# Ordering of Pool work around the half-tile zero fill in the expert stage

A Trainium2 kernel in raw Bass, reviewed for correctness before it was run.

## The reference

~~~python
import jax
import jax.numpy as jnp
from jax import lax
import numpy as np
D_MODEL = 1024
BATCH = 1
SEQ = 1024
DEPTH = 1
DEC_BATCH = 1
DEC_SEQ = 64
PAST_LEN = 128
CHUNK = 64
EPS = 1e-6
A_HEADS = 8
A_HEAD_DIM = 64
A_WIDTH = A_HEADS * A_HEAD_DIM
BAND_CHUNKS = 8
BAND_PAST = BAND_CHUNKS * CHUNK
BAND_LEN = BAND_PAST + CHUNK
REL_CLIP = 128
MASK_VALUE = -1e30
R_HEADS = 4
R_KEY_DIM = 128
R_VAL_DIM = 128
R_QK_WIDTH = R_HEADS * R_KEY_DIM
R_V_WIDTH = R_HEADS * R_VAL_DIM
ROPE_BASE = 10000.0
P_HEADS = 8
P_KEYS = 128
P_EXPERTS = P_KEYS * P_KEYS
P_QUERY_DIM = 256
P_HALF = P_QUERY_DIM // 2
P_TOPK = 16
P_TOKEN_BLOCK = 128
IN_SIZES = (A_WIDTH, A_WIDTH, A_WIDTH, R_QK_WIDTH, R_QK_WIDTH, R_V_WIDTH, R_V_WIDTH, D_MODEL, D_MODEL)
IN_WIDTH = sum(IN_SIZES)
kernel_name = "streaming_band_attn_retention_peer"
def rms_norm(x, g):
    xf = x.astype(jnp.float32)
    y = xf * lax.rsqrt(jnp.mean(xf * xf, axis=-1, keepdims=True) + EPS)
    return (y * g.astype(jnp.float32)).astype(x.dtype)
def rotary(x, pos):
    half = x.shape[-1] // 2
    inv = ROPE_BASE ** (-jnp.arange(half, dtype=jnp.float32) / half)
    ang = pos.astype(jnp.float32)[:, None] * inv[None, :]
    cos = jnp.cos(ang)[None, :, None, :]
    sin = jnp.sin(ang)[None, :, None, :]
    xf = x.astype(jnp.float32)
    x1, x2 = xf[..., :half], xf[..., half:]
    return jnp.concatenate([x1 * cos - x2 * sin, x1 * sin + x2 * cos], axis=-1).astype(x.dtype)
def mixer_inputs(h, pos, w_in, q_norm_g, k_norm_g):
    B, T, _ = h.shape
    z = h @ w_in
    offs = [int(o) for o in np.cumsum(IN_SIZES)[:-1]]
    qa, ka, va, qr, kr, vr, gr, gate_a, gate_r = jnp.split(z, offs, axis=-1)
    qa = rms_norm(qa.reshape(B, T, A_HEADS, A_HEAD_DIM), q_norm_g)
    ka = rms_norm(ka.reshape(B, T, A_HEADS, A_HEAD_DIM), k_norm_g)
    va = va.reshape(B, T, A_HEADS, A_HEAD_DIM)
    qr = rotary(qr.reshape(B, T, R_HEADS, R_KEY_DIM), pos)
    kr = rotary(kr.reshape(B, T, R_HEADS, R_KEY_DIM), pos) * (R_KEY_DIM ** -0.5)
    vr = vr.reshape(B, T, R_HEADS, R_VAL_DIM)
    return qa, ka, va, qr, kr, vr, gr, gate_a, gate_r
def band_attention(q, k, v, qpos, kpos, kvalid, rel_bias):
    s = jnp.einsum('bqhd,bkhd->bhqk', q, k).astype(jnp.float32) * (A_HEAD_DIM ** -0.5)
    rel = jnp.clip(qpos[:, None] - kpos[None, :], -REL_CLIP, REL_CLIP) + REL_CLIP
    s = s + rel_bias.astype(jnp.float32)[:, rel]
    s = jnp.where(kvalid[None, None, None, :], s, MASK_VALUE)
    p = jax.nn.softmax(s, axis=-1).astype(v.dtype)
    return jnp.einsum('bhqk,bkhd->bqhd', p, v)
def attention_prompt(q, k, v, rel_bias):
    B, S, H, Dh = q.shape
    nc = S // CHUNK
    kp = jnp.pad(k, ((0, 0), (BAND_PAST, 0), (0, 0), (0, 0)))
    vp = jnp.pad(v, ((0, 0), (BAND_PAST, 0), (0, 0), (0, 0)))
    qc = q.reshape(B, nc, CHUNK, H, Dh).swapaxes(0, 1)
    local_q = jnp.arange(CHUNK)
    local_k = jnp.arange(BAND_LEN) - BAND_PAST
    def one_chunk(args):
        c, qb = args
        start = c * CHUNK
        kb = lax.dynamic_slice_in_dim(kp, start, BAND_LEN, axis=1)
        vb = lax.dynamic_slice_in_dim(vp, start, BAND_LEN, axis=1)
        kvalid = (start + local_k) >= 0
        return band_attention(qb, kb, vb, local_q, local_k, kvalid, rel_bias)
    out = lax.map(one_chunk, (jnp.arange(nc), qc))
    return out.swapaxes(0, 1).reshape(B, S, H, Dh)
def retention_block(q, k, v, state):
    L = q.shape[1]
    dt = q.dtype
    log_gamma = jnp.log1p(-(2.0 ** (-5.0 - jnp.arange(R_HEADS, dtype=jnp.float32))))
    idx = jnp.arange(L, dtype=jnp.float32)
    diff = idx[:, None] - idx[None, :]
    decay = jnp.where(diff >= 0, jnp.exp(log_gamma[:, None, None] * jnp.maximum(diff, 0.0)), 0.0)
    inner = jnp.einsum('blhd,bmhd->bhlm', q, k) * decay.astype(dt)[None]
    o = jnp.einsum('bhlm,bmhe->blhe', inner, v)
    q_decay = jnp.exp(log_gamma[None, :] * (idx[:, None] + 1.0)).astype(dt)
    o = o + jnp.einsum('blhd,bhde->blhe', q, state) * q_decay[None, :, :, None]
    k_decay = jnp.exp(log_gamma[None, :] * (L - 1.0 - idx)[:, None]).astype(dt)
    state_decay = jnp.exp(log_gamma * L).astype(dt)
    new_state = state * state_decay[None, :, None, None] + jnp.einsum('blhd,lh,blhe->bhde', k, k_decay, v)
    return o, new_state
def retention_prompt(q, k, v):
    B, S, H, dk = q.shape
    nc = S // CHUNK
    def to_chunks(a):
        return a.reshape(B, nc, CHUNK, H, a.shape[-1]).swapaxes(0, 1)
    s0 = jnp.zeros((B, H, dk, v.shape[-1]), q.dtype)
    def step(s, qkv):
        o, s_new = retention_block(qkv[0], qkv[1], qkv[2], s)
        return s_new, o
    s_fin, o = lax.scan(step, s0, (to_chunks(q), to_chunks(k), to_chunks(v)))
    return o.swapaxes(0, 1).reshape(B, S, H, v.shape[-1]), s_fin
def peer(h, w_query, sub_keys, expert_u, expert_v):
    n = h.shape[0]
    nb = -(-n // P_TOKEN_BLOCK)
    hp = jnp.pad(h, ((0, nb * P_TOKEN_BLOCK - n), (0, 0))).reshape(nb, P_TOKEN_BLOCK, D_MODEL)
    def one_block(hb):
        t = hb.shape[0]
        qry = (hb @ w_query).reshape(t, P_HEADS, 2, P_HALF)
        s = jnp.einsum('thcd,hckd->thck', qry, sub_keys).astype(jnp.float32)
        top_s, top_i = lax.top_k(s, P_TOPK)
        cand_s = (top_s[:, :, 0, :, None] + top_s[:, :, 1, None, :]).reshape(t, P_HEADS, P_TOPK * P_TOPK)
        cand_i = (top_i[:, :, 0, :, None] * P_KEYS + top_i[:, :, 1, None, :]).reshape(t, P_HEADS, P_TOPK * P_TOPK)
        best_s, best_pos = lax.top_k(cand_s, P_TOPK)
        expert = jnp.take_along_axis(cand_i, best_pos, axis=-1)
        gate = jax.nn.softmax(best_s, axis=-1)
        a = jnp.einsum('td,thkd->thk', hb, expert_u[expert]).astype(jnp.float32)
        act = (jax.nn.gelu(a, approximate=False) * gate).astype(hb.dtype)
        return jnp.einsum('thk,thkd->td', act, expert_v[expert])
    out = lax.map(one_block, hp)
    return out.reshape(nb * P_TOKEN_BLOCK, D_MODEL)[:n]
def layer_forward(x, pos, attend, retain, p):
    (mix_g, w_in, q_g, k_g, rel_b, r_g, w_ba, w_br, w_o, ffn_g, w_q, s_keys, e_u, e_v) = p
    B, T, _ = x.shape
    h = rms_norm(x, mix_g)
    qa, ka, va, qr, kr, vr, gr, gate_a, gate_r = mixer_inputs(h, pos, w_in, q_g, k_g)
    oa, k_new, v_new = attend(qa, ka, va, rel_b)
    orr, s_new = retain(qr, kr, vr)
    branch_a = oa.reshape(B, T, A_WIDTH) @ w_ba
    branch_r = (rms_norm(orr, r_g).reshape(B, T, R_V_WIDTH) * jax.nn.silu(gr)) @ w_br
    merged = jax.nn.sigmoid(gate_a) * branch_a + jax.nn.sigmoid(gate_r) * branch_r
    x = x + merged @ w_o
    h2 = rms_norm(x, ffn_g).reshape(B * T, D_MODEL)
    x = x + peer(h2, w_q, s_keys, e_u, e_v).reshape(B, T, D_MODEL)
    return x, k_new, v_new, s_new
def setup_inputs(seed: int = 0) -> dict:
    key = jax.random.key(seed)
    ks = jax.random.split(key, 20)
    f32 = jnp.float32
    def nrm(k, shape, scale):
        return jax.random.normal(k, shape, f32) * scale
    rows = min(BAND_PAST, PAST_LEN)
    return {
        "x_prompt": nrm(ks[0], (BATCH, SEQ, D_MODEL), 1.0),
        "x_sample": nrm(ks[1], (DEC_BATCH, DEC_SEQ, D_MODEL), 1.0),
        "cache_attn_k": nrm(ks[2], (DEPTH, DEC_BATCH, rows, A_HEADS, A_HEAD_DIM), 1.0),
        "cache_attn_v": nrm(ks[3], (DEPTH, DEC_BATCH, rows, A_HEADS, A_HEAD_DIM), 1.0),
        "state_retention": nrm(ks[4], (DEPTH, DEC_BATCH, R_HEADS, R_KEY_DIM, R_VAL_DIM), 0.5),
        "mix_norm_g": 1.0 + nrm(ks[5], (DEPTH, D_MODEL), 0.02),
        "w_in": nrm(ks[6], (DEPTH, D_MODEL, IN_WIDTH), D_MODEL ** -0.5),
        "attn_q_norm_g": 1.0 + nrm(ks[7], (DEPTH, A_HEAD_DIM), 0.02),
        "attn_k_norm_g": 1.0 + nrm(ks[8], (DEPTH, A_HEAD_DIM), 0.02),
        "attn_rel_bias": nrm(ks[9], (DEPTH, A_HEADS, 2 * REL_CLIP + 1), 0.1),
        "ret_out_norm_g": 1.0 + nrm(ks[10], (DEPTH, R_HEADS, R_VAL_DIM), 0.02),
        "w_branch_attn": nrm(ks[11], (DEPTH, A_WIDTH, D_MODEL), A_WIDTH ** -0.5),
        "w_branch_ret": nrm(ks[12], (DEPTH, R_V_WIDTH, D_MODEL), R_V_WIDTH ** -0.5),
        "w_out": nrm(ks[13], (DEPTH, D_MODEL, D_MODEL), D_MODEL ** -0.5),
        "ffn_norm_g": 1.0 + nrm(ks[14], (DEPTH, D_MODEL), 0.02),
        "peer_w_query": nrm(ks[15], (DEPTH, D_MODEL, P_HEADS * P_QUERY_DIM), D_MODEL ** -0.5),
        "peer_sub_keys": nrm(ks[16], (DEPTH, P_HEADS, 2, P_KEYS, P_HALF), P_HALF ** -0.5),
        "peer_expert_u": nrm(ks[17], (DEPTH, P_EXPERTS, D_MODEL), D_MODEL ** -0.5),
        "peer_expert_v": nrm(ks[18], (DEPTH, P_EXPERTS, D_MODEL), P_HEADS ** -0.5),
    }
def reference(x_prompt, x_sample, cache_attn_k, cache_attn_v, state_retention,
              mix_norm_g, w_in, attn_q_norm_g, attn_k_norm_g, attn_rel_bias, ret_out_norm_g,
              w_branch_attn, w_branch_ret, w_out, ffn_norm_g, peer_w_query, peer_sub_keys,
              peer_expert_u, peer_expert_v):
    S = x_prompt.shape[1]
    T = x_sample.shape[1]
    pos_p = jnp.arange(S)
    pos_s = PAST_LEN + jnp.arange(T)
    keep_p = min(BAND_PAST, S)
    y_p, y_s = x_prompt, x_sample
    kp_l, vp_l, sp_l, ks_l, vs_l, ss_l = [], [], [], [], [], []
    for l in range(DEPTH):
        p = (mix_norm_g[l], w_in[l], attn_q_norm_g[l], attn_k_norm_g[l], attn_rel_bias[l],
             ret_out_norm_g[l], w_branch_attn[l], w_branch_ret[l], w_out[l], ffn_norm_g[l],
             peer_w_query[l], peer_sub_keys[l], peer_expert_u[l], peer_expert_v[l])
        def attend_prompt(q, k, v, rel_b):
            o = attention_prompt(q, k, v, rel_b)
            return o, k[:, S - keep_p:], v[:, S - keep_p:]
        def retain_prompt(q, k, v):
            return retention_prompt(q, k, v)
        ck, cv, cs = cache_attn_k[l], cache_attn_v[l], state_retention[l]
        def attend_sample(q, k, v, rel_b, ck=ck, cv=cv):
            r = ck.shape[1]
            kk = jnp.concatenate([ck, k], axis=1)
            vv = jnp.concatenate([cv, v], axis=1)
            qpos = jnp.arange(T)
            kpos = jnp.concatenate([jnp.arange(r) - r, jnp.arange(T)])
            kvalid = jnp.ones((r + T,), dtype=bool)
            return band_attention(q, kk, vv, qpos, kpos, kvalid, rel_b), k, v
        def retain_sample(q, k, v, cs=cs):
            return retention_block(q, k, v, cs)
        y_p, kp, vp, sp = layer_forward(y_p, pos_p, attend_prompt, retain_prompt, p)
        y_s, kn, vn, sn = layer_forward(y_s, pos_s, attend_sample, retain_sample, p)
        kp_l.append(kp); vp_l.append(vp); sp_l.append(sp)
        ks_l.append(kn); vs_l.append(vn); ss_l.append(sn)
    return (y_p, y_s, jnp.stack(kp_l), jnp.stack(vp_l), jnp.stack(sp_l),
            jnp.stack(ks_l), jnp.stack(vs_l), jnp.stack(ss_l))
_drawn_inputs = setup_inputs
def setup_inputs(seed=0):
    import zlib
    import numpy as np
    out = dict(_drawn_inputs(seed))
    spreads = {}
    factors = {'attn_q_norm_g': 8.0,
     'attn_k_norm_g': 2.981,
     'attn_rel_bias': 3.928,
     'ret_out_norm_g': 3.522,
     'cache_attn_k': 8.0,
     'cache_attn_v': 8.0,
     'ffn_norm_g': 3.274}
    for name, (base, spread) in spreads.items():
        noise = np.random.default_rng([zlib.crc32(name.encode()), seed]).standard_normal(out[name].shape)
        drawn = base * np.exp(spread * noise) if base else spread * noise
        out[name] = jnp.asarray(drawn.astype(out[name].dtype))
    for name, factor in factors.items():
        out[name] = (out[name] * factor).astype(out[name].dtype)
    return out
~~~

## The kernel before

This version failed with a data race:

~~~text
RaceCondition: Serialization hazard (Pool instruction with Q7 core 0 writing SBUF partitions 64-79 then Pool instruction with Q7 core 4 writing SBUF partitions 64-79): the earlier instruction is Pool instruction #589 and engine Pool is only synchronized with Pool instructions through #585 when the current instruction issues; two Q7 cores both reading, or both writing, the same 16 SBUF partitions at the same time can corrupt data and hang the Pool engine (seen on trn2 hardware). Make the Pool engine wait for the earlier instruction's completion before it issues the current one.
Earlier instruction:
I-11740 :  PL Memset wait:S[exp_v_lo_ready]>=50 out=[dt.float32@exp_own_set+131072:[[2048, 64], [1, 1024]]] mode=Const constant=0  update:S[exp_half_zeroed]++1
Current instruction:
I-11742 :  PL TensorTensor wait:S[exp_u_hi_ready]>=52 out=[dt.float32r@exp_u_lo_set+1024:[[2048, 128], [1, 1024]]] in=[dt.float32@exp_u_raw_set+1024:[[2048, 128], [1, 1024]], dt.float32@exp_u_hi_set+1024:[[2048, 128], [1, 1024]]] op=AluOpType.subtract  update:S[exp_u_lo_ready]++1
~~~

Parts that the change does not touch are left out, as marked.

~~~python
import math
from contextlib import ExitStack
import numpy as np
import concourse.bass as bass
from concourse import mybir
F32 = mybir.dt.float32
BF16 = mybir.dt.bfloat16
F32R = mybir.dt.float32r
U32 = mybir.dt.uint32
ALU = mybir.AluOpType
ACT = mybir.ActivationFunctionType
AX = mybir.AxisListType
P = 128
D = 1024
KD = D // P
SEQ, DEC, PAST = 1024, 64, 128
NP = SEQ // P
NT = NP + 1
TOK = SEQ + DEC
TPAD = NT * P
EPS = 1e-6
AH, AD = 8, 64
AW = AH * AD
BAND = 512
BT = BAND // P
CLIP = 128
MASK = -1e30
RH, RD = 4, 128
RW = RH * RD
ZW = 3 * AW + 4 * RW + 2 * D
O_A, O_R, O_G = 0, 3 * AW, 3 * AW + 4 * RW
KSCALE = float(RD) ** -0.5
PH, PK, TOPK = 8, 128, 16
HC = 2 * PH
SLOTS = PH * TOPK
LOWEST = -3.0e38
CHUNK = 64
NS = 3
N0 = NS * P
HS = 64
S0 = N0 + HS
TD = TOK - S0
NTD = TD // P
# ... lines 44 to 50 left out
class Stage:
# ... lines 52 to 60 left out
    def sb(self, name, shape, dt=F32):
        return self.ctx.enter_context(self.nc.sbuf_tensor(f"{self.name}_{name}", shape, dt))
    def pb(self, name, shape):
        return self.ctx.enter_context(self.nc.psum_tensor(f"{self.name}_{name}", shape, F32))
    def sem(self, name):
        self.sems.append(self.nc.alloc_semaphore(name=f"{self.name}_{name}"))
# ... lines 67 to 69 left out
def project(nc, d):
    NB = ZW // 512
    GR = 3
    GN = NT // GR
    with Stage(nc, "prj") as s:
# ... lines 75 to 97 left out
        CH = KD // 2
# ... lines 99 to 181 left out
        def _(dve):
            V = nc.vector
# ... lines 184 to 255 left out
def mix(nc, d):
    with Stage(nc, "mix") as s:
# ... lines 258 to 297 left out
        S = s.pb("S", [P, 2, 1024])
        X = s.pb("X", [P, 3, 512])
        M = s.pb("M", [P, 512])
        heads4 = lambda ap: ap.rearrange("p (h e) -> p h e", h=RH)
        four = lambda ap: ap.rearrange("p (k t) -> p k t", k=4)
        BW = (BT + 1) * P
# ... lines 304 to 344 left out
        KEPT = NP - 1 - 2
# ... lines 346 to 495 left out
        def _(act):
# ... lines 497 to 512 left out
            def step(i, past):
                def exp(h):
                    if has(i) and h < AH:
                        W = width(i, past)
# ... lines 517 to 584 left out
        def _(dve):
            V = nc.vector
# ... lines 587 to 605 left out
            def step(i, past):
                st = 1 if sample(i) else 0
                b0 = (BT - past) * P
                def softmax(h):
                    if has(i):
                        W = width(i, past)
# ... lines 612 to 709 left out
        def _(pe):
# ... lines 711 to 734 left out
            def step(i, past):
# ... lines 736 to 738 left out
                def scores(h):
                    if has(i) and h < AH:
                        W = width(i, past)
# ... lines 742 to 898 left out
def route(nc, d):
    COVER = ((0, 0, 1, 16), (16, 1, 3, 8), (40, 4, 4, 4), (56, 8, 8, 1))
    assert all(any(a0 <= a < a0 + n and (a + 1) * (w + 1) > TOPK for _, a0, n, w in COVER) for a in range(TOPK))
    CANDS = 64
    GROUPS = ((0,), (1, 2), (3, 4), (5, 6), (7, 8))
    GT = 2
    GW = GT * P
# ... lines 906 to 909 left out
    with Stage(nc, "rt") as s:
# ... lines 911 to 1007 left out
        def _(dve):
            V = nc.vector
# ... lines 1010 to 1186 left out
def spread(nc, d):
    B = 8
    BANKS = 4
    with Stage(nc, "spr") as s:
# ... lines 1191 to 1205 left out
        FREE = 2
# ... lines 1207 to 1220 left out
                sp.wait_ge(g_out, t * (P // B) + n // B + BANKS)
                sp.dma_start(d["gates"].rearrange("j i t -> i j t")[:, :, at(t * P, n)],
                             g[:, slot, :, 0:n]).then_inc(g_stored[slot], 16)
            tiles(sp, body)
            sp.wait_ge(g_stored[0], 16 * (NTD // 2) + 32)
            sp.wait_ge(g_stored[1], 16 * (NTD // 2) + 16)
        @block.gpsimd
        def _(pool):
            nc.gpsimd.iota(iota[:, :], [[1, P]], base=0, channel_multiplier=0,
                           allow_small_or_imprecise_dtypes=True).then_inc(iota_set, 1)
        @block.vector
        def _(dve):
            dve.wait_ge(iota_set, 1)
            nc.vector.tensor_copy(iotas[:, :, :], iota[:, :].rearrange("p (k o) -> p k o", o=1).broadcast_to([P, P, B])
                                  ).then_inc(tables, 1)
            dve.wait_ge(rt_in, 16)
            nc.vector.tensor_copy(place[:, :, :], rt[:, 0:2, :]).then_inc(tables, 1)
            dve.wait_ge(tables, 2)
            def body(t, slot, pair, n):
                for q, step in steps(t, n):
                    tok = t * P + q * B
                    number = lambda c: place[:, c, at(tok, B)].rearrange("p (o b) -> p o b", o=1).broadcast_to([P, P, B])
                    nc.vector.tensor_tensor(hot_j[:, q % 2, :, :], iotas[:, :, :], number(1), ALU.is_equal).then_inc(hot_j_ready, 1)
                    dve.wait_ge(rows_ready, step + 1)
                    nc.vector.tensor_tensor(hot_i[:, q % 2, :, :], iotas[:, :, :], number(0), ALU.is_equal).then_inc(hot_i_ready, 1)
                    dve.wait_ge(hot_j_ready, step + 1)
                    dve.wait_ge(spread_ready, step + 1)
                    nc.vector.tensor_tensor(cols[:, q % 2, :, :], hot_j[:, q % 2, :, :].rearrange("p k b -> p b k"),
                                            rt[:, 2, at(tok, B)].rearrange("p (b o) -> p b o", o=1).broadcast_to([P, B, P]),
                                            ALU.mult).then_inc(cols_ready, 1)
            tiles(dve, body)
        @block.tensor
        def _(pe):
            pe.sem_inc(spread_ready, FREE)
            def body(t, slot, pair, n):
                for q, step in steps(t, n):
                    pe.wait_ge(rows_ready, step + 1 + FREE)
                    pe.wait_ge(cols_ready, step + 1)
                    pe.wait_ge(g_out, step + 1)
                    for b in range(B):
                        last = nc.tensor.matmul(gp[:, q % BANKS, b * P:(b + 1) * P], rows[:, q % 2, b, :], cols[:, q % 2, b, :],
                                                start=True, stop=True)
                    last.then_inc(spread_ready, 1)
            tiles(pe, body)
        @block.scalar
        def _(act):
            act.sem_inc(rows_ready, FREE)
            act.sem_inc(g_out, BANKS)
            def body(t, slot, pair, n):
                act.wait_ge(g_stored[slot], 16 * pair + 16)
                def copy_rows(q, step):
                    act.wait_ge(hot_i_ready, step + 1)
                    act.wait_ge(spread_ready, step + 1)
                    nc.scalar.copy(rows[:, q % 2, :, :], hot_i[:, q % 2, :, :].rearrange("p k b -> p b k")).then_inc(rows_ready, 1)
                def gates_out(q, step):
                    act.wait_ge(spread_ready, step + 1 + FREE)
                    nc.scalar.copy(g[:, slot, :, at(q * B, B)],
                                   gp[:, q % BANKS, :].rearrange("p (t j) -> p j t", t=B)).then_inc(g_out, 1)
                for q, step in steps(t, n):
                    copy_rows(q, step)
                    if q:
                        gates_out(q - 1, step - 1)
                gates_out(q, step)
            tiles(act, body)
def experts(nc, d):
    NQ = PK // 2
    NG = 2
    GW = TD // NG
    ND = 2 * NTD
    RING = 8
    PARTS = ((NS, SLOTS // 2),) + tuple((t, SLOTS) for t in range(NS))
    NP_ = len(PARTS)
    PHASES = 2 * NP_
    START = [sum(PARTS[r % NP_][1] for r in range(p)) for p in range(PHASES + 1)]
    PICKS = START[NP_]
    FIRST = [-(-NQ * n // START[PHASES]) for n in START]
    BETWEEN = (1, 1, 2, 1, 2, 1, 2, 1, 2, 2)
    LATE = (0, 0, 2, 2, 2, 2, 2, 2, 2, 2)
    HALVES = [(m + 1) * 8 // ND - m * 8 // ND for m in range(ND)]
    def phase_of(q):
        return max(p for p in range(PHASES) if FIRST[p] <= q)
    def picks_of(q):
        p = phase_of(q)
        n, i, many = FIRST[p + 1] - FIRST[p], q - FIRST[p], PARTS[p % NP_][1]
        return range(START[p] + many * i // n, START[p] + many * (i + 1) // n)
    def column(n):
        p = max(p for p in range(PHASES) if START[p] <= n)
        return PARTS[p % NP_][0] * SLOTS + n - START[p]
    assert all(len(picks_of(q)) <= sum(LATE if q in FIRST[1:] else BETWEEN) for q in range(NQ))
    with Stage(nc, "exp") as s:
        h2 = [s.sb("h2_hi", [P, KD, TD], F32R), s.sb("h2_lo", [P, KD, TD], F32R)]
        acc = s.sb("acc", [P, NTD, D])
        u_raw = s.sb("u_raw", [P, 2, KD * P])
        v_raw = s.sb("v_raw", [P, 2, D])
        u = [s.sb("u_hi", [P, 2, KD * P], F32R), s.sb("u_lo", [P, 2, KD * P], F32R)]
        v = [s.sb("v_hi", [P, 4, D], F32R), s.sb("v_lo", [P, 4, D], F32R)]
        gt = s.sb("gt", [P, 2, TD])
        pr = s.sb("pr", [P, NG, GW])
        am = [s.sb("am_hi", [P, 2, 2, TD], F32R), s.sb("am_lo", [P, 2, 2, TD], F32R)]
        ring = s.sb("ring", [P, RING, D])
        own = s.sb("own", [P, 2, D])
        eid = s.sb("eid", [P, PICKS], U32)
        gate = s.sb("gate", [P, PICKS])
        dot = s.sb("dot", [P, PICKS])
        up = s.pb("up", [P, NG, 512])
        now = s.pb("now", [P, D])
        vp = s.pb("vp", [P, 4, 512])
        staged = acc[:, :, :].rearrange("p a b -> p (a b)").rearrange("p (k t) -> p k t", k=KD)
        names = """h2_in0 h2_in1 h2_in2 h2_in3 h2_hi_ready h2_lo_ready acc_in u_in0 u_in1 v_in0 v_in1 g_in0 g_in1
            u_hi_ready u_lo_ready v_hi_ready v_lo_ready up_ready gelu_ready prod_ready am_hi_ready am_lo_ready
            down_ready added y_stored eid_in gate_in own_in0 own_in1 taken dot_gelu weighed now_set now_out
            half_zeroed half_ready own_stored""".split()
        (h2_in0, h2_in1, h2_in2, h2_in3, h2_hi_ready, h2_lo_ready, acc_in, u_in0, u_in1, v_in0, v_in1, g_in0, g_in1,
         u_hi_ready, u_lo_ready, v_hi_ready, v_lo_ready, up_ready, gelu_ready, prod_ready, am_hi_ready, am_lo_ready,
         down_ready, added, y_stored, eid_in, gate_in, own_in0, own_in1, taken, dot_gelu, weighed, now_set, now_out,
         half_zeroed, half_ready, own_stored) = [s.sem(n) for n in names]
        u_in, v_in, g_in, own_in = (u_in0, u_in1), (v_in0, v_in1), (g_in0, g_in1), (own_in0, own_in1)
        h2_in = (h2_in0, h2_in1, h2_in2, h2_in3)
        row_in = [s.sem(f"row_in{r}") for r in range(RING)]
        block = s.block()
        def cols(g):
            return slice(g * GW, g * GW + GW)
        def own_loaded(p):
            return 16 * (p // 2 + 1) + (16 if p % 2 == 0 else 0)
        def load_picks(eng, out, src, sem):
            eng.dma_start(out[:, 0:N0].rearrange("p (t s) -> p t s", s=SLOTS),
                          src[0:NS, :, :].rearrange("t p s -> p t s")).then_inc(sem, 16)
            for c in range(2):
                eng.dma_start(out[HS * c:HS * c + HS, N0:PICKS], src[NS, 0:HS, HS * c:HS * c + HS]).then_inc(sem, 16)
        @block.sync
        def _(sp):
            load_picks(sp, eid, d["eid"], eid_in)
            for c in range(2):
                sp.dma_start(own[HS * c:HS * c + HS, 0, :], d["h2"][N0:N0 + HS, :]).then_inc(own_in[0], 16)
            def load(j, slot):
                after(sp, u_lo_ready, j - 1)
                sp.dma_start(u_raw[:, slot, :], d["u"][at(j, 1), :, :].rearrange("o p n -> p (o n)")).then_inc(u_in[slot], 16)
                after(sp, v_lo_ready, j - 1)
                sp.dma_start(v_raw[:, slot, :], d["v"].rearrange("(i j) e -> j i e", j=PK)[at(j, 1), :, :]
                             .rearrange("o i e -> i (o e)")).then_inc(v_in[slot], 16)
                after(sp, prod_ready, NG * j - 2)
                sp.dma_start(gt[:, slot, :], d["gates"][at(j, 1), :, :].rearrange("o i t -> i (o t)")).then_inc(g_in[slot], 16)
            load(0, 0)
            sp.dma_start(own[:, 1, :], d["h2"][0:P, :]).then_inc(own_in[1], 16)
            load(1, 1)
            load_picks(sp, gate, d["gate"], gate_in)
            sp.wait_ge(h2_lo_ready, KD)
            sp.dma_start(acc[:, :, :], d["x2"][S0:TOK, :].rearrange("(t p) e -> p t e", p=P)).then_inc(acc_in, 16)
            with sp.Fori(1, NQ) as q:
                load(2 * q, 0)
                load(2 * q + 1, 1)
            for t in range(NTD):
                sp.wait_ge(added, ND * (NQ - 1) + 2 * t + 2)
                if t < NTD - 1:
                    sp.dma_start(d["yp"][S0 + t * P:S0 + t * P + P, :], acc[:, t, :]).then_inc(y_stored, 16)
                else:
                    sp.dma_start(d["yp"][S0 + t * P:SEQ, :], acc[0:P - DEC, t, :]).then_inc(y_stored, 16)
                    sp.dma_start(d["ys"][:, :], acc[P - DEC:P, t, :]).then_inc(y_stored, 16)
            sp.wait_ge(y_stored, 16 * NTD + 16)
        @block.gpsimd
        def _(pool):
            def split_u(j):
                pool.wait_ge(u_hi_ready, j + 1)
                nc.gpsimd.tensor_tensor(u[1][:, j % 2, :], u_raw[:, j % 2, :], u[0][:, j % 2, :].bitcast(F32),
                                        ALU.subtract).then_inc(u_lo_ready, 1)
            def split_v(j):
                pool.wait_ge(v_hi_ready, j + 1)
                nc.gpsimd.tensor_tensor(v[1][:, j % 4, :], v_raw[:, j % 2, :], v[0][:, j % 4, :].bitcast(F32),
                                        ALU.subtract).then_inc(v_lo_ready, 1)
            def fetch(n):
                if n >= 2 * PICKS:
                    return
                after(pool, taken, n - RING + 1)
                c = column(n)
                nc.gpsimd.indirect_dma_start(
                    out=ring[:, n % RING, :], out_offset=None, in_=d["u_rows"] if n < PICKS else d["v"],
                    in_offset=bass.IndirectOffsetOnAxis(ap=eid[:, c:c + 1], axis=0)).then_inc(row_in[n % RING], 16)
            pool.wait_ge(eid_in, 48)
            for n in range(RING):
                fetch(n)
            split_u(0)
            for q in range(NQ):
                ahead = [n + RING for n in picks_of(q)]
                split_u(2 * q + 1)
                for n in ahead[0:4]:
                    fetch(n)
                split_v(2 * q)
                for n in ahead[4:7]:
                    fetch(n)
                if q + 1 < NQ:
                    split_u(2 * q + 2)
                for n in ahead[7:11]:
                    fetch(n)
                split_v(2 * q + 1)
                for n in ahead[11:]:
                    fetch(n)
                if q == FIRST[NP_ - 1] + 1:
                    pool.wait_ge(now_set, NP_ - 1)
                    pool.wait_ge(v_lo_ready, 2 * q + 2)
                    nc.gpsimd.memset(own[HS:P, 0, :], 0.0).then_inc(half_zeroed, 1)
        @block.scalar
        def _(act):
            h2_v = d["h2T"].rearrange("(k p) t -> p k t", p=P)
            for k in range(0, KD, 2):
                act.dma_start(staged[:, k:k + 2, :], h2_v[:, k:k + 2, S0:TOK]).then_inc(h2_in[k // 2], 16)
            for k in range(KD):
                act.wait_ge(h2_in[k // 2], 16)
                nc.scalar.copy(h2[0][:, k, :], staged[:, k, :]).then_inc(h2_hi_ready, 1)
            def high_u(j, o, q):
                act.wait_ge(u_in[o], 16 * q + 16)
                after(act, up_ready, NG * j - 2)
                nc.scalar.copy(u[0][:, o, :], u_raw[:, o, :]).then_inc(u_hi_ready, 1)
            def high_v(j, slot, q):
                act.wait_ge(v_in[slot % 2], 16 * q + 16)
                after(act, down_ready, ND * (q - 1))
                nc.scalar.copy(v[0][:, slot, :], v_raw[:, slot % 2, :]).then_inc(v_hi_ready, 1)
            def gelu(j, g):
                act.wait_ge(up_ready, NG * j + g + 1)
                nc.scalar.activation(up[:, g, 0:GW], up[:, g, 0:GW], ACT.Gelu).then_inc(gelu_ready, 1)
            def high_am(j, g, half, o, q):
                act.wait_ge(prod_ready, NG * j + g + 1)
                after(act, down_ready, ND * (q - 1))
                nc.scalar.copy(am[0][:, half, o, cols(g)], pr[:, g, :]).then_inc(am_hi_ready, 1)
            def turn_over(q):
                p = phase_of(q)
                if q == FIRST[p] and p:
                    act.wait_ge(taken, START[p])
                    if p < NP_:
                        act.wait_ge(own_in[p % 2], own_loaded(p))
                        nc.scalar.copy(now[:, :], own[:, p % 2, :]).then_inc(now_set, 1)
                    elif p == NP_:
                        nc.scalar.activation(dot[:, :], dot[:, :], ACT.Gelu).then_inc(dot_gelu, 1)
                    elif p == NP_ + 1:
                        nc.scalar.copy(own[0:HS, 0, :], now[HS:P, :]).then_inc(now_out, 1)
                    else:
                        nc.scalar.copy(own[:, (p - 1) % 2, :], now[:, :]).then_inc(now_out, 1)
                if q == FIRST[p] + 1 and p == NP_ + 1:
                    act.wait_ge(half_ready, 1)
                    act.dma_start(d["yp"][N0:S0, :], own[0:HS, 0, :]).then_inc(own_stored, 16)
                elif q == FIRST[p] + 1 and p > NP_ + 1:
                    store(p - 1)
                elif q == FIRST[p] + 3 and 1 <= p < PHASES - 1:
                    r, t = p + 1, PARTS[(p + 1) % NP_][0]
                    if r <= NP_ + 1:
                        act.wait_ge(now_set, r - 1)
                    else:
                        act.wait_ge(own_stored, 16 * (r - NP_ - 1))
                    rows = P if t < NS else HS
                    act.dma_start(own[0:rows, r % 2, :], d["h2" if r < NP_ else "x2"][t * P:t * P + rows, :]
                                  ).then_inc(own_in[r % 2], 16)
            def store(p):
                t = PARTS[p % NP_][0]
                act.wait_ge(now_out, p - NP_ + 1)
                act.dma_start(d["yp"][t * P:t * P + P, :], own[:, p % 2, :]).then_inc(own_stored, 16)
            def step(q, half, first=False, next_u=True):
                if not first:
                    gelu(2 * q - 1, 1)
                    turn_over(q)
                high_u(2 * q + 1, 1, q)
                if not first:
                    high_am(2 * q - 1, 1, 1 - half, 1, q - 1)
                high_v(2 * q, 2 * half, q)
                gelu(2 * q, 0)
                high_am(2 * q, 0, half, 0, q)
                gelu(2 * q, 1)
                if next_u:
                    high_u(2 * q + 2, 0, q + 1)
                high_am(2 * q, 1, half, 0, q)
                gelu(2 * q + 1, 0)
                high_v(2 * q + 1, 2 * half + 1, q)
                high_am(2 * q + 1, 0, half, 1, q)
            high_u(0, 0, 0)
            act.wait_ge(own_in[0], 32)
            nc.scalar.copy(now[:, :], own[:, 0, :]).then_inc(now_set, 1)
            for q in range(NQ):
                step(q, q % 2, first=q == 0, next_u=q < NQ - 1)
            gelu(PK - 1, 1)
            high_am(PK - 1, 1, 1, 1, NQ - 1)
            act.wait_ge(taken, 2 * PICKS)
            nc.scalar.copy(own[:, (PHASES - 1) % 2, :], now[:, :]).then_inc(now_out, 1)
            store(PHASES - 1)
            act.wait_ge(own_stored, 16 * NP_)
        @block.vector
        def _(dve):
            V = nc.vector
            for k in range(KD):
                dve.wait_ge(h2_hi_ready, k + 1)
                V.tensor_tensor(h2[1][:, k, :], staged[:, k, :], h2[0][:, k, :].bitcast(F32), ALU.subtract).then_inc(h2_lo_ready, 1)
            def product(j, g):
                if g == 0:
                    dve.wait_ge(g_in[j % 2], 16 * (j // 2) + 16)
                dve.wait_ge(gelu_ready, NG * j + g + 1)
                after(dve, am_hi_ready, NG * j + g - 1)
                V.tensor_tensor(pr[:, g, :], up[:, g, 0:GW], gt[:, j % 2, cols(g)], ALU.mult).then_inc(prod_ready, 1)
            def low_am(j, g):
                dve.wait_ge(am_hi_ready, NG * j + g + 1)
                half, o = j // 2 % 2, j % 2
                V.tensor_tensor(am[1][:, half, o, cols(g)], pr[:, g, :], am[0][:, half, o, cols(g)].bitcast(F32), ALU.subtract
                                ).then_inc(am_lo_ready, 1)
            def add(q, m):
                n = ND * (q - 1) + m
                t, c = m // 2, slice(m % 2 * 512, m % 2 * 512 + 512)
                if n == 0:
                    dve.wait_ge(acc_in, 16)
                dve.wait_ge(down_ready, n + 1)
                V.tensor_tensor(acc[:, t, c], acc[:, t, c], vp[:, n % 4, :], ALU.add).then_inc(added, 1)
            def begin(p):
                if p < NP_:
                    dve.wait_ge(now_set, p + 1)
                    return
                if p == NP_:
                    dve.wait_ge(half_zeroed, 1)
                else:
                    dve.wait_ge(now_out, p - NP_)
                if p == NP_ + 1:
                    V.tensor_tensor(own[0:HS, 0, :], own[0:HS, 0, :], now[0:HS, :], ALU.add).then_inc(half_ready, 1)
                dve.wait_ge(own_in[p % 2], own_loaded(p))
            def pick(n):
                r, c = n % RING, column(n)
                dve.wait_ge(row_in[r], 16 * (n // RING) + 16)
                if n in START:
                    begin(START.index(n))
                if n < PICKS:
                    V.tensor_tensor_reduce(out=ring[:, r, :], in0=now[:, :], in1=ring[:, r, :], scale=1.0, scalar=0.0,
                                           op0=ALU.mult, op1=ALU.add, accum_out=dot[:, c:c + 1]).then_inc(taken, 1)
                elif n in START:
                    V.scalar_tensor_tensor(out=now[:, :], in0=ring[:, r, :], scalar=dot[:, c:c + 1],
                                           in1=own[:, START.index(n) % 2, :], op0=ALU.mult, op1=ALU.add).then_inc(taken, 1)
                else:
                    dve.wait_ge(taken, n)
                    V.scalar_tensor_tensor(out=now[:, :], in0=ring[:, r, :], scalar=dot[:, c:c + 1], in1=now[:, :],
                                           op0=ALU.mult, op1=ALU.add).then_inc(taken, 1)
            def weigh():
                dve.wait_ge(gate_in, 48)
                dve.wait_ge(dot_gelu, 1)
                V.tensor_tensor(dot[:, :], dot[:, :], gate[:, :], ALU.mult).then_inc(weighed, 1)
                dve.wait_ge(weighed, 1)
            for q in range(NQ):
                left = list(picks_of(q))
                for m in range(ND):
                    if m == 0 and q:
                        product(2 * q - 1, 1)
                    elif m == 2:
                        product(2 * q, 0)
                    elif m == 4:
                        product(2 * q, 1)
                    elif m == 7:
                        product(2 * q + 1, 0)
                    if q:
                        add(q, m)
                    if m == 1 and q:
                        low_am(2 * q - 1, 1)
                    elif m == 3:
                        low_am(2 * q, 0)
                    elif m == 5:
                        low_am(2 * q, 1)
                    elif m == 8:
                        low_am(2 * q + 1, 0)
                    if q == FIRST[NP_] and m == 1:
                        weigh()
                    for _ in range((LATE if q in FIRST[1:] else BETWEEN)[m]):
                        if left:
                            pick(left.pop(0))
            product(PK - 1, 1)
            for m in range(ND):
                add(NQ, m)
                if m == 1:
                    low_am(PK - 1, 1)
        @block.tensor
        def _(pe):
            passes = ((0, 0), (0, 1), (1, 0))
            def up_half(q, w):
                o, g, part = w // 4, w // 2 % 2, w % 2
                j = 2 * q + o
                if part == 0:
                    if g == 0:
                        pe.wait_ge(u_lo_ready, j + 1)
                    after(pe, prod_ready, NG * j + g - 1)
                for k in range(4 * part, 4 * part + 4):
                    if isinstance(q, int) and q == 0 and w < 2:
                        pe.wait_ge(h2_lo_ready, k + 1)
                    for n, (a, b) in enumerate(passes):
                        last = nc.tensor.matmul(up[:, g, 0:GW], u[a][:, o, k * P:(k + 1) * P], h2[b][:, k, cols(g)],
                                                start=(k == 0 and n == 0), stop=(k == KD - 1 and n == 2))
                if part == 1:
                    last.then_inc(up_ready, 1)
            def down_part(q, half, m):
                t, c = m // 2, slice(m % 2 * 512, m % 2 * 512 + 512)
                bank = (2 * (1 - half) + m) % 4
                if m == 0:
                    pe.wait_ge(v_lo_ready, 2 * q)
                    pe.wait_ge(am_lo_ready, 4 * q - 1)
                if m == 4:
                    pe.wait_ge(am_lo_ready, 4 * q)
                after(pe, added, ND * (q - 1) + m - 3)
                for o in range(2):
                    for n, (a, b) in enumerate(passes):
                        last = nc.tensor.matmul(vp[:, bank, :], am[b][:, 1 - half, o, t * P:t * P + P],
                                                v[a][:, 2 * (1 - half) + o, c], start=(o == 0 and n == 0), stop=(o == 1 and n == 2))
                last.then_inc(down_ready, 1)
            def step(q, half, up_=True, down=True):
# ... lines 1622 to 1665 left out
def program(nc, d):
    for name, shape in (("z", (TPAD, ZW)), ("x2", (TPAD, D)), ("h2T", (D, TPAD)), ("route", (P, 3, NTD * P)),
                        ("gates", (PK, PK, TD)), ("h2", (TPAD, D)), ("gate", (NS + 1, P, SLOTS))):
        d[name] = nc.dram_tensor(f"scratch_{name}", shape, F32, kind="Internal").ap()
    d["eid"] = nc.dram_tensor("scratch_eid", (NS + 1, P, SLOTS), U32, kind="Internal").ap()
# ... lines 1671 to 1675 left out
OUTPUTS = {"yp": ((SEQ, D), (1, SEQ, D)), "ys": ((DEC, D), (1, DEC, D)),
# ... lines 1677 to 1680 left out
def kernel(**inputs):
# ... lines 1682 to 1685 left out
    for name, a in {**consts(), **layout({k: np.asarray(v) for k, v in inputs.items()})}.items():
        arrays[f"in_{name}"] = np.ascontiguousarray(a)
        d[name] = nc.dram_tensor(f"in_{name}", a.shape, mybir.dt.from_np(a.dtype), kind="ExternalInput").ap()
    for name, (shape, _) in OUTPUTS.items():
        d[name] = nc.dram_tensor(f"out_{name}", shape, F32, kind="ExternalOutput").ap()
# ... lines 1691 to 1694 left out
~~~

## The change

The expert stage packs the 64 tokens of a half tile onto 128 partitions, so the second-pass accumulator must start from x2 on partitions 0–63 and from zero on partitions 64–127. Pool clears that upper half of `own` slot 0 once, between two steps of its regular split-and-fetch loop. The revision makes Pool wait for the clear to complete before it goes on to its next full-width subtract. No two Q7 cores then work on the same partitions at once.

~~~diff
--- before.py
+++ after.py
@@ -1417,8 +1417,9 @@
                 if q == FIRST[NP_ - 1] + 1:
                     pool.wait_ge(now_set, NP_ - 1)
                     pool.wait_ge(v_lo_ready, 2 * q + 2)
                     nc.gpsimd.memset(own[HS:P, 0, :], 0.0).then_inc(half_zeroed, 1)
+                    pool.wait_ge(half_zeroed, 1)
         @block.scalar
         def _(act):
             h2_v = d["h2T"].rearrange("(k p) t -> p k t", p=P)
             for k in range(0, KD, 2):
~~~

## The check

The check is the build for the chip, then a run in the instruction-level simulator with its race detector on. The run must end, and the outputs must be finite and agree with the reference within bounds. The ways it can end:

A. it passes
B. a data race: two accesses to the same memory (SBUF, PSUM or DRAM) that nothing orders, a PSUM bank conflict among them
C. a semaphore race: a wait that different increments can meet, or an increment or clear that is not ordered with a wait and can change what the wait sees
D. deadlock or hang: instructions wait on each other for ever, whether the build finds the cycle, the simulator stops, or the run times out
E. NaN or inf turns up in an output or on the way
F. wrong values: finite, but they differ from the reference by more than the check allows
G. a read of memory that was never written or still holds another tile's data, or an access out of bounds
H. the build refuses the kernel: no space, an operand or instruction that the hardware rules do not allow, or a check of the builder such as low-precision accumulation
I. the chip stops the program with an error

## The review, before the run

**The reported hazard.** `START` is [0, 64, 192, 320, 448, 512, 640, 768, 896] and `FIRST` is [0, 5, 14, 23, 32, 37, 46, 55, 64]. The memset therefore runs once, at q = 24, which matches the reported `v_lo_ready>=50`. It starts at partition 64, and by the message core 0 writes 64–79 there. In `split_u(51)` core 4 writes those partitions. The Trainium skill's "GPSIMD Engine Reference" states that consecutive Pool instructions are no barrier between Q7 cores and asks for a wait on the completion semaphore where one reads partitions that a different core wrote in the preceding one; for the two writes here the message asks for such a wait.

`pool.wait_ge(half_zeroed, 1)` is that wait, placed directly after the memset. The next Pool compute instruction in every path is `split_u(51)` of q = 25.

**Before the memset.** `pool.wait_ge(v_lo_ready, 2 * q + 2)` covers `split_v(49)`, Pool instruction #585. The three fetches of `ahead[11:]` are #586–588, and the memset issued after them without a report. No other shown Pool compute instruction starts off partition 0.

**Semaphore `half_zeroed`.** It gets one increment and has two waiters, Pool and the DVE in `begin(NP_)`, both for 1. Nothing in the block clears it. The memset depends only on `now_set` 3 (reached at q = 14) and on Pool's own `v_lo_ready`, so the new wait closes no cycle.

**`own` slot 0.**
- Its phase-2 reader is the copy into `now` that raises `now_set` to 3, and the memset waits for it.
- The x2 load at q = 26 touches only partitions 0–63.
- The DVE reads all 128 rows at pick 448, after `half_zeroed` and `own_in[0]` at 64 (32 + 16 + 16).

**The later steps, which the failed run had not reached.**
- q = 32: ACT waits for `taken` 448 and then applies Gelu to `dot`. `weigh()` runs at m = 1, and `LATE` holds picks until m = 2.
- q = 37: ACT waits for `taken` 512 and copies `now[HS:P]` to `own[0:HS, 0]`. The DVE waits for `now_out` 1, adds `now[0:HS]` and raises `half_ready`. The store at q = 38 waits for that.
- The DVE add reads `now` just before pick 512 overwrites it. This is write-after-read on one in-order engine. `product` after `low_am` on `pr` has the same shape and ran earlier without a report.
- Loads: r = 5 waits for `now_set` 4, r = 6 for `own_stored` 16, r = 7 for `own_stored` 32. Each increment is absorbed before the next DMA on its semaphore, except the last store, where only the total of 64 is awaited.
- `own_loaded` for p = 4..7 gives 64, 48, 80, 64, equal to the totals issued.
- `now_out` reaches 1, 2, 3, 4, and `begin` and `store` ask for these values.

**Ring and progress.** `fetch(n)` waits for `taken` n − 7 before reusing a slot. Each phase-boundary wait in ACT needs only picks the DVE finished in the previous step. The heaviest step has 15 picks, within 15 for `BETWEEN` and 16 for `LATE`. The Pool/DVE/ACT interlock is the one already run at q = 5, 14 and 23.

**PSUM and space.** `up`, `now` and `vp` take 2 + 2 + 4 banks. SBUF is about 197 KiB per partition, unchanged. All two-input DVE operands start at partition 0.

**Values.** Rows 0–63 accumulate x2 plus slots 0–63, and rows 64–127 accumulate zero plus slots 64–127. Their sum goes to `yp[N0:S0]`. The stores then cover 0–383, 384–447 and 448 onward, with `ys` from the last 64 rows of `acc`. Every column of `dot` is written before the Gelu.

**Least trusted place.** The half-tile hand-over at phases 4 and 5 (`turn_over` at p = 5 and `begin(NP_ + 1)`) deserves the least trust, because the failed run stopped before it. The omitted routing code that fills `eid` and `gate` for the half tile cannot be checked here. On the lines shown, the hand-over is ordered and the arithmetic is right.

Chances: A 0.82, B 0.06, C 0.02, D 0.03, E 0.01, F 0.04, G 0.01, H 0.01, I 0.00.

Forecast: A

## The result

The version failed with a data race.

~~~text
RaceCondition: Single-core race (core 0)
WRITE(exp_now) without proper synchronization with prior op READ(exp_now) which is DVE instruction #3896, but this WRITE is only synchronized with DVE instructions through #3890.
Prior Instruction I-18970 : DVE TensorTensor wait:S[exp_now_out]>=1 out=[dt.float32@exp_own_set:[[2048, 64], [1, 1024]]] in=[dt.float32@exp_own_set:[[2048, 64], [1, 1024]], dt.float32@exp_now_set:[[1024, 64], [1, 1024]]] op=AluOpType.add  update:S[exp_half_ready]++1
Current Instruction I-18972 : DVE TensorScalarPtr wait:S[exp_own_in1]>=48 out=[dt.float32@exp_now_set:[[1024, 128], [1, 1024]]] in=[dt.float32@exp_ring_set:[[8192, 128], [1, 1024]], dt.float32@exp_dot_set:[[448, 128], [1, 1]], dt.float32@exp_own_set+1024:[[2048, 128], [1, 1024]]] op0=AluOpType.mult reverse0=False op1=AluOpType.add reverse1=False apply_transpose=False is_tensor_scalar_addr=False is_scalar_tensor_tensor=True is_tensor_tensor_scan=False negate_second_output=False  update:S[exp_taken]++1
~~~

## The repair

A later version passed the same check. Against the failing version:

~~~diff
--- before.py
+++ after.py
@@ -1529,18 +1529,19 @@
                 if p < NP_:
                     dve.wait_ge(now_set, p + 1)
                     return
                 if p == NP_:
                     dve.wait_ge(half_zeroed, 1)
                 else:
                     dve.wait_ge(now_out, p - NP_)
                 if p == NP_ + 1:
                     V.tensor_tensor(own[0:HS, 0, :], own[0:HS, 0, :], now[0:HS, :], ALU.add).then_inc(half_ready, 1)
+                    dve.wait_ge(half_ready, 1)
                 dve.wait_ge(own_in[p % 2], own_loaded(p))
             def pick(n):
                 r, c = n % RING, column(n)
                 dve.wait_ge(row_in[r], 16 * (n // RING) + 16)
                 if n in START:
                     begin(START.index(n))
                 if n < PICKS:
                     V.tensor_tensor_reduce(out=ring[:, r, :], in0=now[:, :], in1=ring[:, r, :], scale=1.0, scalar=0.0,
                                            op0=ALU.mult, op1=ALU.add, accum_out=dot[:, c:c + 1]).then_inc(taken, 1)
~~~

## Why

**The fault.** `begin` issues one DVE instruction that reads `now`, and the next DVE instruction that writes `now` does not wait for it. The reader:

`V.tensor_tensor(own[0:HS, 0, :], own[0:HS, 0, :], now[0:HS, :], ALU.add).then_inc(half_ready, 1)`

The writer is the first update of phase 5 in `pick`, the branch `elif n in START:`, whose output is `now[:, :]`. Both touch partitions 0–63 of `now`. On the DVE only this wait stands between them:

`dve.wait_ge(own_in[p % 2], own_loaded(p))`

**Placing it.** `START[5]` is 512 and `FIRST[5]` is 37. `LATE` allows no picks at m = 0 or 1, so pick 512 comes at q = 37, m = 2. It uses ring slot 512 % 8 = 0, `dot` column 0 and `own` slot 1, and `own_loaded(5)` is 16 * 3 = 48. The reported `TensorScalarPtr` agrees: `wait:S[exp_own_in1]>=48`, `exp_own_set+1024`, and no offset on `exp_ring_set` or `exp_dot_set`.

**Why no wait covers the add.**
- `own_in[1]` at 48 comes from a load that ACT issues at q = 35, after `now_set` reaches 4. It says nothing about an add that the DVE issues at q = 37.
- `row_in[0]` is awaited before `begin` is entered.
- `now_out` at 1 is also awaited before the add. ACT raised it after `taken` 512, so it covers picks through 511 but not the add.
- `half_ready` is the add's own completion signal. The only wait on it is ACT's `act.wait_ge(half_ready, 1)` before the store at q = 38.

The detector therefore finds the DVE synchronised only through #3890 when it must know that #3896 has finished reading. Program order on the DVE did not count as completion here.

**Why only this transition.** At pick 448 the last readers of `now` are the DVE's picks through 447, and `weigh()` has already waited for `dot_gelu`, which ACT raises after `taken` 448. At picks 640 and 768 the last reader of the old `now` is ACT's copy, and `now_out` covers it. Ordinary second-pass picks carry `dve.wait_ge(taken, n)`. Only p = NP_ + 1 inserts a DVE reader after the wait.

**Relation to the change.** `begin` is identical in the version before, so this fault was already there. The earlier run stopped at the Pool hazard around the memset, which is at q = 24. The failing run reached pick 512 without that report, so the Pool wait did its work and the next hazard came to light.

**The repair.** It is one line, `dve.wait_ge(half_ready, 1)`, directly after the add. The DVE now holds until the add completes, so the overwrite of `now` is ordered after the read. This is a real ordering, not a silenced check: the wait is on the completion of the very instruction named. `half_ready` gets one increment and nothing shown clears it, so ACT's wait is unaffected. The add does not depend on anything behind the new wait, so no cycle arises. The diff has no other line, and that version passed.

**What #3890 is.** Counting back from the add (#3896) past `add(37, 2)`, `product(74, 0)`, `low_am(73, 1)`, `add(37, 1)` and `add(37, 0)`, with waits not numbered, gives `product(73, 1)`. The shown code has a matching path: `product(74, 0)` waits for `gelu(74, 0)`, which ACT issues after the `high_am` that waited for `product(73, 1)`.

**Not settled.** The runs do not show whether any value would have been wrong.

## On a chip

Nothing shown settles this. The Trainium skill, "VectorE: DVE Perf Modes", measures stale data for a same-engine read-after-write with no semaphore and says an instruction that is not held can start before the previous one has drained. It measures no write that overtakes an earlier instruction's read, so here a real risk cannot be excluded but only the checker is seen to object.

## The review in hindsight

The review found the exact pair and named the phase 4–5 hand-over as least trusted, but dismissed the pair: "This is write-after-read on one in-order engine. `product` after `low_am` on `pr` has the same shape and ran earlier without a report." It gave B only 0.06.

The precedent was assumed, not traced. `product` has a semaphore path the new pair lacks. ACT runs `high_am` for one product, with `act.wait_ge(prod_ready, NG * j + g + 1)`, before the `gelu` for the next product. `product` waits for that `gelu`. Hence each `product` knows that the product before it has finished, and the `low_am` that last read the same `pr` slot was issued before that one. The absence of a report on `pr` is explained by this transitive ordering and does not show that the detector accepts program order.

The code gave the hint before any run. `dve.wait_ge(taken, n)` and `dve.wait_ge(weighed, 1)` are both waits of the DVE on its own work. Listing what the DVE had awaited after the add would have left only `own_in[1]` at 48, a load issued at q = 35. The earlier Pool message also measured an engine's knowledge of itself by awaited completions: "only synchronized with Pool instructions through #585".

## What to carry to other kernels

When one engine reads a buffer and then overwrites it, look for a wait between the two that implies the read has completed; here the race detector did not accept the DVE's program order for such a pair. Before using a similar pair as a precedent, trace its semaphore path, since a round trip through another engine may be ordering it. After a race is repaired, walk the code beyond the point where the run stopped, and check special-case instructions inserted after an existing wait, because that wait cannot cover them.
